# A change to a kernel

A Trainium2 kernel in raw Bass. Each change is traced through the code before it is run; then its result is given, and at the end why.

## The inputs

From the reference program:

~~~python
D_MODEL = 1024
BATCH = 1
SEQ = 512
DEPTH = 1
CHUNK = 64
N_MEM = 256
EPS = 1e-6
NEG_INF = -1e30
N_NORMS = 6
BRANCH_DIM = D_MODEL // 2
N_BRANCH = 3
HEAD_DIM = 64
A_Q_HEADS = BRANCH_DIM // HEAD_DIM
A_KV_HEADS = 2
A_GROUP = A_Q_HEADS // A_KV_HEADS
A_Q_DIM = A_Q_HEADS * HEAD_DIM
A_KV_DIM = A_KV_HEADS * HEAD_DIM
WINDOW = 128
WINDOW_CHUNKS = WINDOW // CHUNK
ATT_BLOCK = 128
SGU_CHUNK = 128
SGU_GROUPS = 4
SGU_DIM = BRANCH_DIM
SGU_GROUP_DIM = SGU_DIM // SGU_GROUPS
POOL_WINDOWS = (2, 4, 8, 16)
POOL_GROUPS = 4
POOL_DIM = BRANCH_DIM
POOL_GROUP_DIM = POOL_DIM // POOL_GROUPS
IN_SIZES = (A_Q_DIM, A_KV_DIM, A_KV_DIM, SGU_DIM, SGU_DIM, POOL_DIM, N_BRANCH * D_MODEL)
IN_DIM = A_Q_DIM + 2 * A_KV_DIM + 2 * SGU_DIM + POOL_DIM + N_BRANCH * D_MODEL
MEM_HEADS = 4
MEM_HEAD_DIM = 128
MEM_DIM = MEM_HEADS * MEM_HEAD_DIM
D_FF = 4 * D_MODEL
MLA_HEADS = 8
MLA_Q_RANK = 384
MLA_KV_RANK = 256
MLA_NOPE_DIM = 64
MLA_ROPE_DIM = 32
MLA_V_DIM = 64
FOX_HEADS = 8
def setup_inputs(seed=0):
    out = dict(first_inputs(seed))
    for name, value in second_inputs(seed + 1).items():
        if name != "x":
            out[name + "_2"] = value
    return out
def setup_inputs(seed=0):
    import zlib
    import numpy as np
    out = dict(_drawn_inputs(seed))
    spreads = {}
    factors = {'attn_sinks': 8.0,
     'b_ada_2': 8.0,
     'norm1_g_2': 8.0,
     'mla_qa_g_2': 8.0,
     'mla_kva_g_2': 8.0,
     'w_uq_2': 4.902,
     'mla_q_g_2': 8.0,
     'mla_k_g_2': 8.0,
     'fox_q_g_2': 8.0,
     'fox_k_g_2': 8.0,
     'b_f_2': 4.184,
     'norm2_g_2': 8.0}
    for name, (base, spread) in spreads.items():
        noise = np.random.default_rng([zlib.crc32(name.encode()), seed]).standard_normal(out[name].shape)
        drawn = base * np.exp(spread * noise) if base else spread * noise
        out[name] = __import__('jax').numpy.asarray(drawn.astype(out[name].dtype))
    for name, factor in factors.items():
        out[name] = (out[name] * factor).astype(out[name].dtype)
    return out
~~~

## The kernel

This version passes the check below. Parts that the changes do not touch are left out, as marked.

~~~python
import math
from contextlib import ExitStack
import numpy as np
import concourse.bass as bass
from concourse import mybir
F32 = mybir.dt.float32
U32 = mybir.dt.uint32
I32 = mybir.dt.int32
ALU = mybir.AluOpType
ACT = mybir.ActivationFunctionType
AX_X = mybir.AxisListType.X
P = 128
SEQ = 512
NT = SEQ // P
HALVES = 2
TH = NT // HALVES
W = TH * P
D = 1024
KB = D // P
N_MEM = 256
EPS = 1e-6
FAR = 1e30
FF_BLOCKS = 32
# ... lines 24 to 39 left out
PH = 2
# ... lines 41 to 63 left out
COLS = {}
_at = 0
for _name, _n in (("c", 8), ("g0", 8), ("g1", 8), ("g2", 8), ("g3", 8), ("g4", 8), ("g5", 8),
                  ("g_mem", 8), ("pool_scale", 4), ("qa_g", 3), ("kva_g", 2), ("norm1_g", 8)):
    COLS[_name] = slice(_at, _at + _n)
    _at += _n
N_COLS = _at
ROWS = {}
_at = 0
for _name, _n in (("sinks", 8), ("b_f", 8), ("mla_q_g", QK), ("mla_k_g", QK), ("fox_q_g", 64), ("fox_k_g", 64)):
    ROWS[_name] = slice(_at, _at + _n)
    _at += _n
N_ROWS = _at
CST = {"ident": slice(0, 128), "mask_band": slice(128, 384), "mask_causal": slice(384, 896),
       "inv_freq": slice(896, 912), "iota": slice(912, 944), "tri": slice(944, 1072), "nibble": slice(1072, 1104),
       "place": slice(1104, 1112), "group": slice(1112, 1128)}
N_CST = 1128
STREAM = (("sgu_v", 4), ("pool_c", 4), ("sgu_u", 4), ("v_attn", 1), ("q_attn", 4), ("k_attn", 1),
          ("gate0", 8), ("branch0", 4), ("gate1", 8), ("branch1", 4), ("gate2", 8), ("branch2", 4),
          ("out", 8), ("kv_mem_k", 4), ("kv_mem_v", 4), ("q_mem", 4), ("o_mem", 4), ("up", 32), ("down", 32),
          ("cq_ckv", 5), ("misc", 1), ("fox_v", 4), ("uq", 3), ("ukv", 2), ("fox_q", 4), ("fox_k", 4), ("o2", 8), ("pq", 16))
N_CHUNKS = sum(n for _, n in STREAM)
FIRST_CHUNK = {}
_at = 0
for _name, _n in STREAM:
    FIRST_CHUNK[_name] = _at
    _at += _n
ORDER = [list(range(N_CHUNKS)),
# ... lines 92 to 101 stand in the diff
    for _name, _n in OUTS:
        if _h and _name in ONCE:
            continue
        LIN[_h][_name] = _at
        _at += _n
    LIN[_h]["end"] = _at
# ... lines 108 to 119 stand in the diff
          "norm2", "up", "down", "norm3", "cq", "lat", "fox_qk", "turn", "mla", "fturn", "fox", "o2", "h2", "pq", "end")
MAGIC = 12582912.0
TWO_PI_A = 6.28125
TWO_PI_B = 0.0019350051879882812
TWO_PI_C = 2 * math.pi - TWO_PI_A - TWO_PI_B
class Steps:
    def __init__(self, eng, own):
        self.eng, self.own, self.count = eng, own, {}
    def __call__(self, ins, sem=None):
        sem = self.own if sem is None else sem
# ... lines 130 to 133 left out
class Pace:
    HEAD, BOTH, TAIL, BEHIND = 2.6, 3.6, 1.9, 6.0
    def __init__(self):
        self.mark, self.lin = {}, []
    def at(self, hf, stage, part=0.0):
# ... lines 139 to 141 left out
    def dot(self, n):
        if n >= HALF_ROWS:
            return math.inf
        first = self.mark[0, "pq"] + 12.0
# ... lines 146 to 150 left out
        last = HALF_ROWS - 1 - V_LAG
        return self.dot(V_LAG + min(i, last)) + max(i - last, 0) * self.TAIL + self.BEHIND
class Between:
    def __init__(self, work):
        self.work, self.next = work, next(work)
    def until(self, now):
        while self.next is not None and self.next <= now:
            self.next = next(self.work, None)
    def rest(self):
# ... lines 160 to 165 left out
    for hf in range(HALVES):
# ... lines 167 to 194 left out
def build(nc, T, out):
    plan = attention_plan()
    pace = Pace()
    with ExitStack() as ctx:
# ... lines 199 to 214 left out
        xT = region(X0, KB, W)
        hT = region(H0, KB, W)
        zT = region(Z0, KB, W)
        sqT = region(S0, KB, W)
# ... lines 219 to 237 left out
        kmT = region(F0, 4, N_MEM)
        vm = region(F0 + 1024, 2, 512)
        qmT = region(F0 + 4704, 4, W)
        ymT = region(F0 + 5728, 4, W)
        hid = region(F0, FF_BLOCKS, W)
# ... lines 243 to 262 left out
        mod = region(U0, 6, D)
        memT = region(U0 + 6144, KB, N_MEM)
# ... lines 265 to 274 left out
        gate2 = sb("gate2", [P, D])
        onehot = sb("onehot", [P, 2 * TOPK * TOPK])
        cand = sb("cand", [P, TOPK * TOPK])
        cols = sb("cols", [P, N_COLS])
        rows = sb("rows", [P, N_ROWS])
        cst = sb("cst", [P, N_CST])
        ones = sb("ones", [P, P])
# ... lines 282 to 298 left out
        mod_cols = sm(2 * KB)
# ... lines 300 to 322 left out
        def row_of(hf, s):
            return mod[:, 2 + s, :] if hf == 0 else rows_b[:, s, :]
# ... lines 325 to 328 left out
        kmT_d = nc.dram_tensor("kmT_d", (P, 4, N_MEM), F32).ap()
        vm_d = nc.dram_tensor("vm_d", (P, 2, 512), F32).ap()
        rows_d = nc.dram_tensor("rows_d", (1, 3 * D), F32).ap()
        x2_d = nc.dram_tensor("x2_d", (P, TH, D), F32).ap()
        psum_all = ctx.enter_context(nc.psum_tensor("bank", [P, 8 * 512], F32))
        psum = [psum_all[:, i * 512:(i + 1) * 512] for i in range(8)]
        turn_bank, y_bank = psum[4], psum[6:8]
        o_bank, pt_bank, s_bank = psum[0], (psum[1], psum[2]), (psum[3], psum[5])
        rbc = psum[5][:, 0:W]
        names = ("consts_in cols_in rows_in x_in mem_in sgu_in sgu_back cnt_in ada_b_in pos_in sub_in rows_back gn2_in mem_back mla_back fox_back "
# ... lines 339 to 345 stand in the diff
                 "u_used gl_ready w_ready idx_turned idxT_ready w_turned wide_ready v_used y_freed y_ready stored "
                 "act_own dve_own").split()
        S = {n: sem(n) for n in names}
        w_landed = [sem(f"w_landed{i}") for i in range(RING)]
        ada_landed = [sem(f"ada_landed{i}") for i in range(ADA_RING)]
        u_landed = [sem(f"u_landed{i}") for i in range(U_BUFS)]
        v_landed = [sem(f"v_landed{i}") for i in range(V_BUFS)]
        block = ctx.enter_context(nc.Block())
        @block.sync
        def _(sp):
            w = T["w_stream"]
            done = [0]
            def weights(hf, first, last):
                for c in ORDER[hf]:
                    if first <= c < last:
# ... lines 361 to 365 left out
            sp.dma_start(cols[:, :], T["cols"]).then_inc(S["cols_in"], 16)
            o2, pq = FIRST_CHUNK["o2"], FIRST_CHUNK["pq"]
            for hf in range(HALVES):
                if hf == 0:
                    weights(0, 0, o2 + RING - 1)
                else:
                    weights(1, 0, 4)
                    sp.wait_ge(S["lin_evacuated"], LIN[0]["end"])
                    sp.dma_start(region(Z0, 1024), T["sgu_rows"].to_broadcast([P, 1024])).then_inc(S["sgu_back"], 16)
# ... lines 375 to 377 left out
                    sp.wait_ge(S["lin_evacuated"], LIN[1]["out"])
                    sp.wait_ge(S["mem_saved"], 32)
                    sp.dma_start(kmT, kmT_d).then_inc(S["mem_back"], 16)
                    sp.dma_start(vm, vm_d).then_inc(S["mem_back"], 16)
                    weights(1, FIRST_CHUNK["out"] + RING + 1, FIRST_CHUNK["fox_v"])
                    sp.wait_ge(S["lin_evacuated"], LIN[1]["down"] + KB)
# ... lines 384 to 398 left out
                else:
                    sp.wait_ge(S["rows_saved"], 16)
                    sp.dma_start(region(F0 + 2048, 3 * D), rows_d.to_broadcast([P, 3 * D])).then_inc(S["rows_back"], 16)
                sp.dma_start(sub_keys, T["sub_keys"]).then_inc(S["sub_in"], 16)
                if hf == 0:
                    sp.wait_ge(S["lin_evacuated"], LIN[0]["o2"])
                    sp.dma_start(xT, T["xT"][1]).then_inc(S["x_in"], 16)
# ... lines 406 to 419 left out
        def _(gp):
            gp.memset(ones[:, :], 1.0).then_inc(S["ones_ready"], 1)
            gp.memset(eps[:, :], EPS).then_inc(S["ones_ready"], 1)
            gp.memset(w_wide[:, :], 0.0).then_inc(S["wide_zero"], 1)
            gp.memset(region(U0, 6 * D), 0.0).then_inc(S["acc_zero"], 1)
            gp.dma_start(memT, T["memT"]).then_inc(S["mem_in"], 16)
            gp.dma_start(region(Z0, 1024), T["sgu_rows"].to_broadcast([P, 1024])).then_inc(S["sgu_in"], 16)
            gp.dma_start(w_pool, T["w_pool"]).then_inc(S["sgu_in"], 16)
            gp.dma_start(w_spT, T["w_spT"]).then_inc(S["sgu_in"], 16)
            gp.dma_start(inv_cnt[:, :, :].rearrange("p a b -> p (a b)"), T["inv_cnt"].to_broadcast([P, 4 * POOL_PAD])).then_inc(S["cnt_in"], 16)
            gp.dma_start(rows[:, :], T["rows"].to_broadcast([P, N_ROWS])).then_inc(S["rows_in"], 16)
            gp.dma_start(pos_i[:, :], T["positions"]).then_inc(S["pos_in"], 16)
            gp.wait_ge(S["acc_zero"], 1)
            gp.dma_start(mod[0:1, :, :].rearrange("p a b -> p (a b)"), T["b_ada"]).then_inc(S["ada_b_in"], 16)
            for p in range(48):
                if p >= ADA_RING:
                    gp.wait_ge(S["ada_used"], p - ADA_RING + 1)
                k, s = p // 6, p % 6
                gp.dma_start(ada_ring[:, p % ADA_RING, :], T["w_ada"][k * P:(k + 1) * P, s * D:(s + 1) * D]).then_inc(ada_landed[p % ADA_RING], 16)
            gp.wait_ge(S["lin_evacuated"], LIN[0]["cq"])
            gp.dma_start(mod[:, 0, :], T["norm2_g"].to_broadcast([P, D])).then_inc(S["gn2_in"], 16)
            gp.wait_ge(S["gain2_ready"], 1)
            gp.dma_start(rows_d, mod[0:1, 2:5, :].rearrange("p a b -> p (a b)")).then_inc(S["rows_saved"], 16)
# ... lines 443 to 480 left out
        def _(pe):
# ... lines 482 to 484 left out
            clock = [0.0]
            experts_now = [None]
            mm = pe.matmul
            EARLY, LATE, FIRST = 4.0, 5.0, 4.0
            def tick(us):
                clock[0] += us
                if experts_now[0] is not None:
                    experts_now[0].until(clock[0] - LATE)
            def fill():
                if experts_now[0] is not None:
                    experts_now[0].until(clock[0] + EARLY)
# ... lines 496 to 506 left out
            def bank():
                n = lin[0] - 3
                if n > 0:
                    pe.wait_ge(S["lin_evacuated"], n)
                lin[0] += 1
                return psum[(lin[0] - 1) % 4]
            def results(ins, n=1):
                ins.then_inc(S["lin_ready"], n)
                pace.lin += [clock[0]] * n
            def linear_fm(src, n_chunks, kb=KB, first_wait=None):
                for c in range(n_chunks):
                    w = take()
                    for m in range(KB // kb):
                        b = bank()
                        for k in range(kb):
                            if first_wait is not None and c == 0 and m == 0:
                                first_wait(k)
                            last = mmw(b[:, 0:W], w[:, (m * kb + k) * P:(m * kb + k + 1) * P], src[:, k, :],
                                       start=k == 0, stop=k == kb - 1)
                        results(last)
                    release[0] += 1
                    tick(3.55)
            def tok_chunks(banks, src, c0, c1, n_chunks, width, kb=KB, first_wait=None):
                for c in range(c0, c1):
                    w = take()
                    for kk in range(kb // n_chunks):
                        k = c * (kb // n_chunks) + kk
                        if first_wait is not None:
                            first_wait(k)
                        for t in range(TH):
                            last = mmw(banks[t][:, 0:width], src[:, k, t * P:(t + 1) * P], w[:, kk * width:(kk + 1) * width],
                                       start=k == 0, stop=k == kb - 1)
                    release[0] += 1
                    tick(3.55)
                return last
            def linear_tok(src, n_chunks, width, kb=KB, first_wait=None):
                banks = [bank() for _ in range(TH)]
                results(tok_chunks(banks, src, 0, n_chunks, n_chunks, width, kb, first_wait), TH)
            norms = [0]
# ... lines 546 to 582 stand in the diff
            def attend(hf, kind, each, q_of, k_of, v_of):
                units, dv, ends = plan[hf, kind]["units"], plan[hf, kind]["dv"], plan[hf, kind]["ends"]
                n = len(units)
                pe.wait_ge(S["lin_evacuated"], lin[0])
                def turned_room(r):
                    if r >= 2:
                        pe.wait_ge(S["pt_copied"], r - 1)
                for i in range(n + 6):
                    if i < n:
# ... lines 592 to 596 left out
                        mm(s_bank[u % 2][:, 0:nk], q_of(x), k_of(x, b0 * P, nk), start=True, stop=True).then_inc(S["s_ready"], 1)
                        if i == 1:
                            fill()
# ... lines 600 to 676 left out
            def dense(hf):
# ... lines 678 to 681 left out
                if hf == 0:
# ... lines 683 to 685 left out
                    tok_chunks(banks, x0T, 0, 2, 4, 512, first_wait=x0_block)
                    pe.wait_ge(S["ones_ready"], 2)
                    sums(KB, b=b_sums)
                    results(tok_chunks(banks, x0T, 2, 4, 4, 512, first_wait=x0_block), TH)
# ... lines 690 to 692 left out
                    linear_fm(hT, 4, first_wait=h_block)
                else:
                    linear_tok(hT, 4, 512, first_wait=h_block)
# ... lines 696 to 704 left out
                pe.wait_ge(S["q_zero"], hf + 1)
                if hf:
                    pe.wait_ge(S["prev_ready"], 1)
# ... lines 708 to 714 left out
                for g in range(4):
                    b = bank()
                    for t in range(TH):
                        last = mm(b[:, t * P:(t + 1) * P], vS[:, t, g * P:(g + 1) * P], w_spT[:, g, :], start=True, stop=True)
                    results(last)
                pe.wait_ge(S["pooled_ready"], 4 * (hf + 1))
                for g in range(4):
                    b = bank()
                    results(mm(b[:, 0:W], w_pool[:, g, :], cT[:, g, POOL_PAD:], start=True, stop=True))
                tick(4.0)
                for n, y in enumerate((yaT, uT, ycT)):
                    mark(f"branch{n}")
                    linear_fm(hT, 8)
                    if n == 1:
                        pe.wait_ge(S["yb_ready"], 4 * (hf + 1))
                    if n == 2:
                        pe.wait_ge(S["lin_evacuated"], LIN[hf]["pooled"] + 4)
                    linear_fm(y, 4, kb=4)
                mark("out")
# ... lines 734 to 750 stand in the diff
                       lambda x: qmT[:, x["h"], x["tl"] * P:(x["tl"] + 1) * P],
                       lambda x, k0, nk: kmT[:, x["h"], 0:nk],
                       lambda x, b: vm[:, b, x["h"] * P:(x["h"] + 1) * P])
# ... lines 754 to 779 stand in the diff
                for m in range(KB):
                    b = bank()
                    for q in range(4):
                        w = take()
                        for k in range(KB):
                            last = mmw(b[:, 0:W], w[:, k * P:(k + 1) * P], hid[:, q * KB + k, :],
                                       start=q == 0 and k == 0, stop=q == 3 and k == KB - 1)
                        release[0] += 1
# ... lines 788 to 795 stand in the diff
                sums(3)
                sums(2, first=3)
                banks = [bank() for _ in range(TH)]
                tok_chunks(banks, hT, 0, 2, 4, 512)
                spread()
                results(tok_chunks(banks, hT, 2, 4, 4, 512), TH)
                spread()
                h_seen[0] += KB
                mark("lat")
                def linear_latent(first, nb, width):
                    ws = []
                    for half in range(2):
                        banks = [bank() for _ in range(TH)]
                        for k in range(nb):
                            if half == 0:
                                ws.append(take())
                            for t in range(TH):
                                last = mmw(banks[t][:, 0:width], cqT[:, first + k, t * P:(t + 1) * P],
                                           ws[k][:, half * width:(half + 1) * width], start=k == 0, stop=k == nb - 1)
                        results(last, TH)
                    release[0] += nb
                    tick(nb * 3.3)
                pe.wait_ge(S["cqn_ready"], 5 * hf + 3)
                linear_latent(0, 3, 384)
                pe.wait_ge(S["cqn_ready"], 5 * hf + 5)
# ... lines 821 to 900 left out
                pe.wait_ge(S["lin_evacuated"], LIN[hf]["pq"])
                pe.wait_ge(S["sub_in"], 16 * (hf + 1))
                def key_scores(h):
                    pe.wait_ge(S["lin_evacuated"], LIN[hf]["pq"] + ((2, 6)[h] if h < 2 else 4 * h))
# ... lines 905 to 924 left out
        def _(ac):
# ... lines 926 to 932 left out
            def evac(dst, func=ACT.Copy, width=512, rows_=P, src=None, **kw):
                b = ready()
                s = b[0:rows_, 0:width] if src is None else src(b)
                ac.activation(dst, s, func, **kw).then_inc(S["lin_evacuated"], 1)
            def squares(src_of, nb, wait=None, sq=sqT):
                for k in range(nb):
                    if wait is not None:
                        wait(k)
                    ac.activation(sq[:, k, :], src_of(k), ACT.Square).then_inc(S["sq_ready"], 1)
            norms = [0]
            def norm_std(width, std=std):
                norms[0] += 1
                b = ready(between=False)
                if norms[0] > 1:
                    ac.wait_ge(S["diag_ready"], norms[0] - 1)
                ac.activation(std, b[:, 0:TH], ACT.Sqrt, scale=1.0 / width, bias=eps[:, 0:1]).then_inc(S["lin_evacuated"], 1)
            def attend(hf, kind, dst):
                units, ends = plan[hf, kind]["units"], plan[hf, kind]["ends"]
                n = len(units)
                for i in range(n + 6):
                    until(hf, kind, i / (n + 6))
                    if i < n:
# ... lines 955 to 960 left out
                        ac.activation(probs[:, u % 3, 0:nk], s_bank[u % 2][:, 0:nk], ACT.Exp, scale=-1.0,
                                      bias=neg_m[:, pr, x["h"]:x["h"] + 1],
# ... lines 963 to 966 left out
                    if 2 <= i <= n + 1:
# ... lines 968 to 973 left out
                        ac.activation(probsT[:, u % 2, 0:nk], pt_bank[x["r"] % 2][:, 0:nk], ACT.Copy).then_inc(S["pt_copied"], 1)
                    if i in ends:
                        x = ends[i]
                        ac.wait_ge(S["pt_ready"], x["ro"] + 1)
                        ac.activation(dst[:, 0:4, x["tl"] * P:(x["tl"] + 1) * P],
                                      pt_bank[x["ro"] % 2][:, :].rearrange("p (a b) -> p a b", a=4), ACT.Copy).then_inc(S["pt_copied"], 1)
# ... lines 980 to 986 left out
            def widen(h):
# ... lines 988 to 995 left out
                ac.activation(w_wide[:, lo:lo + PER_HEAD * step].rearrange("p (i w) -> p i w", i=PER_HEAD)[:, :, 0:P]
                              .rearrange("p i (s c) -> p i s c", s=N_CG)[:, :, :, 0:GT],
                              turn_bank[:, at_:at_ + P].rearrange("p (s i a) -> p i s a", s=N_CG, i=PER_HEAD),
                              ACT.Copy).then_inc(S["wide_ready"], 1)
# ... lines 1000 to 1010 left out
            experts_now = Between(experts())
            def until(hf, stage, part=0.0):
                if hf:
                    experts_now.until(pace.at(hf, stage, part))
            def dense(hf):
                if hf == 0:
                    ac.dma_start(xT, T["xT"][0]).then_inc(S["x_in"], 16)
# ... lines 1018 to 1023 left out
                    ac.activation(silu_c, cols[:, COLS["c"]], ACT.Sigmoid).then_inc(S["sig_c"], 1)
# ... lines 1025 to 1042 left out
                ac.activation(std, rstd, ACT.Sqrt, scale=1.0 / 512, bias=eps[:, 0:1]).then_inc(S["vstd_ready"], 1)
                for t in range(TH):
                    evac(v1[:, 1 + t, :], width=P)
                until(hf, "qkv", 0.2)
                for j in range(4):
                    b = ready()
                    ac.activation(q1T[0:64, j, :], b[0:64, 0:W], ACT.Copy, scale=-0.125)
                    ac.activation(q1T[64:128, 4 + j, :], b[64:128, 0:W], ACT.Copy, scale=-0.125).then_inc(S["lin_evacuated"], 1)
                evac(k1T[:, P:], width=W)
                until(hf, "band")
                attend(hf, "band", yaT)
                for g in range(4):
                    evac(spT[:, g, :], width=W)
                for g in range(4):
                    evac(ycT[:, g, :], width=W, scale=cols[:, COLS["pool_scale"]][:, g:g + 1])
                for n in range(3):
                    if n == 0:
                        ac.wait_ge(S["yb_ready"], 4 * (hf + 1))
                    else:
                        ac.wait_ge(S["merged_ready"], 3 * KB * hf + KB * n)
                    for k in range(KB):
                        until(hf, f"branch{n}", k / 12)
                        evac(gates[:, k, :], ACT.Sigmoid, width=W)
# ... lines 1066 to 1087 stand in the diff
                    ac.wait_ge(S["lin_evacuated"], lin[0])
                    ac.dma_start(kmT_d, kmT).then_inc(S["mem_saved"], 16)
# ... lines 1090 to 1121 stand in the diff
                    b = ready()
                    ac.activation(sqT[:, k, :], b[:, 0:W], ACT.Square).then_inc(S["sq_ready"], 1)
                    ac.activation(cqT[:, k, :], b[:, 0:W], ACT.Copy).then_inc(S["lin_evacuated"], 1)
                for t in range(TH):
                    evac(misc_tok[:, t, :], width=40)
                norm_std(384)
                norm_std(256)
                until(hf, "cq", 0.7)
                for t in range(TH):
                    evac(v_fox[:, t, :])
                ac.wait_ge(S["fl_arg"], hf + 1)
                ac.activation(fl_b, fl_b, ACT.Exp, scale=-1.0).then_inc(S["fl_exp"], 1)
                ac.wait_ge(S["fl_exp"], 2 * hf + 1)
                ac.activation(fl_b, fl_b, ACT.Ln, bias=ones[:, 0:1]).then_inc(S["fl_exp"], 1)
# ... lines 1136 to 1139 left out
                def tok_squares(n, src, width):
                    if n >= 1:
                        ac.wait_ge(S["tok_ss"], 4 * hf + n)
                    ac.wait_ge(S["lin_evacuated"], lin[0])
                    ac.activation(sq_tok[:, 0:TH * HEADS * width].rearrange("p (a d) -> p a d", d=width), src, ACT.Square)\
                      .then_inc(S["tok_std"], 1)
                def tok_std(n, width):
                    ac.wait_ge(S["tok_ss"], 4 * hf + n + 1)
                    ac.activation(r_tok, ss_tok, ACT.Sqrt, scale=1.0 / width, bias=eps[:, 0:1]).then_inc(S["tok_std"], 1)
# ... lines 1149 to 1182 left out
                if hf == 0:
                    ac.wait_ge(S["lin_evacuated"], lin[0])
# ... lines 1185 to 1193 left out
                if hf == 0:
                    ac.wait_ge(S["lin_evacuated"], lin[0])
# ... lines 1196 to 1208 left out
                for t in range(TH):
# ... lines 1210 to 1213 left out
                    ac.activation(o2_tok[:, t, :], x_tok[:, t, :], ACT.Square, accum_out=std[:, t:t + 1]).then_inc(S["h2_sq"], 1)
                    ac.wait_ge(S["h2_sq"], g + 1)
                    ac.activation(rstd[:, t:t + 1], std[:, t:t + 1], ACT.Sqrt, scale=1.0 / D, bias=eps[:, 0:1]).then_inc(S["h2_std"], 1)
# ... lines 1217 to 1233 left out
                assert lin[0] == LIN[hf]["end"]
            for hf in range(HALVES):
                dense(hf)
            ac.wait_ge(S["lin_evacuated"], LIN[1]["end"])
            for t in range(TH):
                for half in range(2):
                    ac.activation(psum[2 * t + half][:, :], h2_b[:, t, half * 512:(half + 1) * 512], ACT.Copy).then_inc(S["h2_copied"], 1)
            experts_now.rest()
        @block.vector
        def _(ve):
            st = Steps(ve, S["dve_own"])
            norms = [0]
            def evacuated(n):
                experts_now.until(pace.lin[n - 1])
                ve.wait_ge(S["lin_evacuated"], n)
            def spread(sums_out, std=std, rstd=rstd):
                norms[0] += 1
                ve.wait_ge(S["lin_evacuated"], sums_out + 1)
                st(ve.reciprocal(rstd, std))
                st(ve.tensor_tensor(diag[:, :, :], ident.unsqueeze(1).to_broadcast([P, TH, P]),
                                    rstd.unsqueeze(2).to_broadcast([P, TH, P]), ALU.mult), S["diag_ready"])
                ve.wait_ge(S["rbc_ready"], norms[0])
            def scale_blocks(dst, src, gain, nb, sem_):
                for k in range(nb):
                    st(ve.scalar_tensor_tensor(dst[:, k, :], src[:, k, :], gain[:, k:k + 1], rbc, ALU.mult, ALU.mult), sem_)
            def add_squares(hf, name):
                for k in range(KB - 1):
                    ve.wait_ge(S["sq_ready"], SQUARES[hf][name] + k + 1)
# ... lines 1262 to 1272 stand in the diff
                    ada(ada_done[0])
                    ada_done[0] += 1
            def ada(a):
                s = a % 6
                if a == 0:
                    ve.wait_ge(S["ada_b_in"], 16)
                if s == 0:
                    st(ve.tensor_copy(c_now, silu_c[:, a // 6:a // 6 + 1]))
                ve.wait_ge(ada_landed[a % ADA_RING], 16 * (a // ADA_RING + 1))
                st(ve.scalar_tensor_tensor(mod[:, s, :], ada_ring[:, a % ADA_RING, :], c_now[:, 0:1], mod[:, s, :],
                                           ALU.mult, ALU.add), S["ada_used"])
            def attend(hf, kind):
# ... lines 1285 to 1288 left out
                for i in range(n + 5):
                    until(hf, kind, i / (n + 6))
                    if i < n:
# ... lines 1292 to 1298 left out
                        if kind == "band":
                            st(ve.tensor_tensor_reduce(out=s[:, 0:nk], in0=s[:, 0:nk], in1=cst[:, CST["mask_band"]][:, 256 - nk:256],
                                                       scale=1.0, scalar=3.0e38, op0=ALU.add, op1=ALU.min, accum_out=mx[:, pr, h:h + 1]))
# ... lines 1302 to 1328 left out
            def route(n):
# ... lines 1330 to 1333 left out
                ve.wait_ge(S["lin_evacuated"], LIN[hf]["pq"] + ks_out(h, t % TH) + 1)
# ... lines 1335 to 1387 left out
            def weigh(k):
                ve.wait_ge(S["gate_exp"], k + 1)
                g3 = gate_w[:, k % 2, :].rearrange("p (h s) -> p h s", h=PH)
# ... lines 1391 to 1447 left out
            experts_now = Between(experts())
            BEHIND = dict.fromkeys(("band", "mem", "lat", "fox_qk", "turn", "mla", "fturn", "fox"), 10.0)
            def until(hf, stage, part=0.0):
                if hf:
                    experts_now.until(pace.at(hf, stage, part) - BEHIND.get(stage, 0.0))
            def dense(hf):
# ... lines 1454 to 1468 left out
                else:
                    ve.wait_ge(S["lin_evacuated"], LIN[0]["end"])
# ... lines 1471 to 1473 left out
                    st(ve.tensor_copy(v1[:, 0, :], v_prev[:, :]), S["prev_ready"])
# ... lines 1475 to 1483 left out
                for t in range(TH):
                    evacuated(lin["sgu_v"] + t + 1)
                    sq = region(S0 + 2048 + 512 * t, 512)
# ... lines 1487 to 1526 left out
                for g in range(4):
                    evacuated(lin["sp"] + g + 1)
                    sp = spT[:, g, :].rearrange("p (t i) -> p t i", t=TH)
                    st(ve.tensor_tensor(sp, sp, b_sp_row[:, g, :].unsqueeze(1).to_broadcast([P, TH, P]), ALU.add))
                    st(ve.tensor_tensor(uT[:, g, :], uT[:, g, :], spT[:, g, :], ALU.mult), S["yb_ready"])
                for n in range(3):
# ... lines 1533 to 1535 left out
                    for k in range(KB):
                        until(hf, f"branch{n}", (8 + k / 2) / 12)
                        evacuated(lin[f"branch{n}"] + k + 1)
                        if n == 0:
                            st(ve.tensor_tensor(merged[:, k, :], gates[:, k, :], sqT[:, k, :], ALU.mult), S["merged_ready"])
                        else:
                            st(ve.tensor_tensor(sqT[:, k, :], gates[:, k, :], sqT[:, k, :], ALU.mult))
# ... lines 1543 to 1579 stand in the diff
                    a3 = ang.rearrange("p (t n) -> p t n", t=NT)
                    st(ve.tensor_tensor(a3, pos_f.unsqueeze(2).to_broadcast([P, NT, ROPE_HALF]),
                                        cst[:, CST["inv_freq"]].unsqueeze(1).to_broadcast([P, NT, ROPE_HALF]), ALU.mult))
                    st(ve.tensor_scalar(turns, ang, 1.0 / (2 * math.pi), MAGIC, ALU.mult, ALU.add))
                    st(ve.tensor_scalar(turns, turns, -MAGIC, None, ALU.add))
                    for part in (TWO_PI_A, TWO_PI_B, TWO_PI_C):
                        st(ve.scalar_tensor_tensor(ang, turns, -part, ang, ALU.mult, ALU.add))
                    lim = 3.1415925
                    st(ve.tensor_scalar(sin_t, ang, lim, -lim, ALU.min, ALU.max))
                    st(ve.tensor_scalar(cos_t, ang, math.pi / 2, None, ALU.add))
                    st(ve.tensor_scalar(turns, cos_t, math.pi, -2 * math.pi, ALU.is_gt, ALU.mult))
                    st(ve.tensor_tensor(cos_t, cos_t, turns, ALU.add))
# ... lines 1592 to 1595 left out
                spread(lin["ss_latent"])
                for k in range(3):
                    st(ve.scalar_tensor_tensor(cqT[:, k, :], cqT[:, k, :], cols[:, COLS["qa_g"]][:, k:k + 1], rbc,
                                               ALU.mult, ALU.mult), S["cqn_ready"])
                spread(lin["ss_latent"] + 1)
                for k in range(2):
                    st(ve.scalar_tensor_tensor(cqT[:, 3 + k, :], cqT[:, 3 + k, :], cols[:, COLS["kva_g"]][:, k:k + 1], rbc,
# ... lines 1603 to 1623 left out
                def rotate(src):
                    x1, x2 = src[:, :, :, 64:80], src[:, :, :, 80:96]
# ... lines 1626 to 1705 left out
def lay_out(i):
# ... lines 1707 to 1732 left out
    cols = np.concatenate([col(g("c_2")[0])] + [col(gn[k]) for k in range(6)] +
# ... lines 1734 to 1771 left out
~~~

## The check

Each version is built for the chip and then run in the instruction-level simulator with its race detector on. The run must end, and the outputs must be finite and agree with the reference within bounds. A version can fail by a data race, a semaphore race, a deadlock, NaN or inf, wrong values, a read of memory that it has not written, or a refusal by the build. The simulator fills memory that was never written with NaN and refuses most reads of bytes that still belong to an earlier tile.

## Change 1, to the kernel above

~~~diff
--- before.py
+++ after.py
@@ -92,10 +92,12 @@
          [c for c in range(N_CHUNKS) if not FIRST_CHUNK["kv_mem_k"] <= c < FIRST_CHUNK["q_mem"]]]
 OUTS = (("ss0", 1), ("sgu_v", 2), ("ss_mem", 1), ("pool_c", 4), ("sgu_u", 4), ("v_attn", 2), ("q_attn", 4), ("k_attn", 1), ("sp", 4), ("pooled", 4),
         ("gate0", 8), ("branch0", 8), ("gate1", 8), ("branch1", 8), ("gate2", 8), ("branch2", 8), ("out", 8), ("ss1", 1),
-        ("kv_mem_k", 4), ("ss2", 1), ("kv_mem_v", 2), ("q_mem", 4), ("o_mem", 8), ("ss3", 1), ("mod_cols", 1), ("ss4", 1), ("mod_rows", 8), ("up", 32), ("down", 8), ("ss5", 1), ("ss6", 1),
+        ("kv_mem_k", 4), ("kv_mem_v", 2), ("q_first", 2), ("ss2", 1), ("q_mem", 2), ("o_mem", 8), ("ss3", 1), ("mod2", 2), ("mod3", 2), ("mod4", 2),
+        ("up_first", 2), ("ss4", 1), ("up", 30), ("down", 8), ("ss5", 1), ("mod_cols", 1), ("mod5", 2), ("ss6", 1),
         ("cq", 5), ("misc", 2), ("ss_latent", 2), ("fox_v", 2), ("uq", 4), ("ukv", 4), ("fox_q", 2), ("fox_k", 2), ("fcum", 1),
         ("kT", 4), ("qT", 4), ("fkT", 4), ("fqT", 4), ("x_tok", 4), ("o2", 4), ("ss_next", 1), ("h2T", 4), ("pq", 32))
-ONCE = ("ss0", "ss_mem", "kv_mem_k", "kv_mem_v", "mod_cols", "mod_rows", "ss_next")
+ONCE = ("ss0", "ss_mem", "kv_mem_k", "kv_mem_v", "mod_cols", "mod2", "mod3", "mod4", "mod5", "ss_next")
+FIRST_OUTS = 2
 LIN = [{}, {}]
 _at = 0
 for _h in range(HALVES):
@@ -108,12 +110,14 @@
 SQUARES = [{}, {}]
 _at = 0
 for _h in range(HALVES):
-    for _name, _n in (("x0", 8), ("mem", 8), ("z1", 8), ("x1", 8), ("z2", 8), ("x2", 8), ("z3", 8), ("x3", 8), ("latent", 5), ("next", 8)):
+    for _name, _n in (("x0", 8), ("mem", 8), ("z1", 8), ("x1", 4), ("z2", 8), ("x2", 4), ("z3", 8), ("x3", 4), ("latent", 5), ("next", 8)):
         if _h and _name in ("x0", "mem", "next"):
             continue
         SQUARES[_h][_name] = _at
         _at += _n
-ADDED = {key: n + 1 for n, key in enumerate(((0, "z1"), (0, "z2"), (0, "z3")))}
+ADDED = {(h, name): 5 * h + n + 1 for h in range(HALVES) for n, name in enumerate(("z1", "x1", "z2", "x2", "z3"))}
+def out_at(lin, first, rest, k):
+    return lin[first] + k if k < FIRST_OUTS else lin[rest] + k - FIRST_OUTS
 def ks_out(h, t):
     return (2 if h == 0 else 4 * h + 4 if h < HEADS - 1 else 4 * h + 2) + t
 STAGES = ("norm0", "sgu", "qkv", "band", "sp", "branch0", "branch1", "branch2", "out", "norm1", "q_mem", "mem", "o_mem",
@@ -339,7 +343,7 @@
                  "vfox_back x2_back mem_saved kv_saved mla_saved rows_saved x2_saved "
                  "w_used x0_ready lin_ready lin_evacuated sq_ready sq_added diag_ready rbc_ready h_ready mem_ready "
                  "ones_ready acc_zero sig_c x_ready silu_ready v_sq_ready vstd_ready vs_ready wsp_ready yb_ready pooled_ready "
-                 "q_zero prev_ready merged_ready hid_ready ada_used cqn_ready "
+                 "q_zero prev_ready merged_ready qm_ready hid_scaled hid_ready mod_ready ada_used cqn_ready "
                  "s_ready neg_ready p_ready pt_ready pt_copied av_done o_normed sink_arg sink_exp "
                  "fl_arg fl_exp fl_ready ext_ready trig_arg trig_ready gain2_ready tok_sq tok_ss tok_std tok_ready "
                  "h2_sq h2_std h2_ready h2_copied x2_ready routed e_ready gate_arg gate_exp wide_zero "
@@ -546,37 +550,40 @@
             sq_seen = [0]
             def sums_of_added(hf, name):
                 b = bank()
-                for k in (0, KB - 1):
-                    pe.wait_ge(S["sq_ready"], SQUARES[hf][name] + KB)
-                    if k == 0:
-                        pe.wait_ge(S["sq_added"], ADDED[hf, name])
+                n, other = (KB, KB - 1) if name[0] == "z" else (KB // 2, 1)
+                pe.wait_ge(S["sq_ready"], SQUARES[hf][name] + n)
+                pe.wait_ge(S["sq_added"], ADDED[hf, name])
+                for k in (0, other):
                     for t in range(TH):
                         last = mm(b[:, t:t + 1], sqT[:, k, t * P:(t + 1) * P], ones[:, 0:1],
-                                  start=k == 0 and t == 0, stop=k == KB - 1, skip_group_check=True)
-                sq_seen[0] += KB
+                                  start=k == 0 and t == 0, stop=k == other, skip_group_check=True)
+                sq_seen[0] += n
                 results(last)
-            def sums(nb, first=0, sq=sqT, b=None):
+            def sums(nb, first=0, sq=sqT, b=None, each=1):
                 b = bank() if b is None else b
                 for k in range(nb):
-                    sq_seen[0] += 1
+                    if k % each == 0:
+                        sq_seen[0] += 1
                     pe.wait_ge(S["sq_ready"], sq_seen[0])
                     for t in range(TH):
                         last = mm(b[:, t:t + 1], sq[:, first + k, t * P:(t + 1) * P], ones[:, 0:1],
                                   start=k == 0 and t == 0, stop=k == nb - 1, skip_group_check=True)
                 results(last)
-            def spread():
+            def spread(may_fill=False):
                 norms[0] += 1
-                fill()
+                if may_fill:
+                    fill()
                 pe.wait_ge(S["diag_ready"], norms[0])
                 mm(rbc, ones[:, :], diag[:, :, :], start=True, stop=True).then_inc(S["rbc_ready"], 1)
-            def norm(added=None):
-                if added in ADDED:
-                    sums_of_added(*added)
-                else:
-                    sums(KB)
-                spread()
-                clock[0] += 8.0
+            def norm(hf, name):
+                sums_of_added(hf, name)
+                spread(True)
+                clock[0] += 6.0
                 fill()
+            def mod_row(s):
+                for half in range(2):
+                    b = bank()
+                    results(mm(b[:, :], ones[:, :], mod[:, s, half * 512:(half + 1) * 512], start=True, stop=True))
             h_seen = [0]
             def h_block(k):
                 pe.wait_ge(S["h_ready"], h_seen[0] + k + 1)
@@ -734,17 +741,24 @@
                 pe.wait_ge(S["merged_ready"], 3 * KB * (hf + 1))
                 linear_fm(merged, 8)
                 mark("norm1")
-                norm((hf, "z1"))
-                if hf == 0:
+                if hf == 0:
+                    sums_of_added(hf, "z1")
                     pe.wait_ge(S["mem_ready"], KB)
-                    linear_fm(memT, 4)
-                norm()
-                if hf == 0:
+                    linear_fm(memT, 1)
+                    spread()
+                    linear_fm(memT, 3)
                     linear_tok(memT, 4, 512)
+                else:
+                    norm(hf, "z1")
                 mark("q_mem")
-                linear_fm(hT, 4, first_wait=h_block)
+                linear_fm(hT, FIRST_OUTS, first_wait=h_block)
+                sums_of_added(hf, "x1")
+                linear_fm(hT, 1)
+                spread()
+                linear_fm(hT, 1)
                 h_seen[0] += KB
                 mark("mem")
+                pe.wait_ge(S["qm_ready"], 4 * (hf + 1))
                 if hf:
                     pe.wait_ge(S["mem_back"], 32)
                 attend(hf, "mem", 2.2,
@@ -754,26 +768,21 @@
                 mark("o_mem")
                 linear_fm(ymT, 4, kb=4)
                 mark("norm2")
-                norm((hf, "z2"))
-                if hf == 0:
+                if hf == 0:
+                    sums_of_added(hf, "z2")
                     pe.wait_ge(S["ada_used"], 48)
-                    b = bank()
-                    for j in range(2 * KB):
-                        last = mm(b[:, j:j + 1], mod[:, 0:2, :].rearrange("p a b -> p (a b)")[:, j * P:(j + 1) * P], ones[:, 0:1],
-                                  start=True, stop=True)
-                    results(last)
-                    sums(KB)
-                    for s in range(2, 6):
-                        if s == 4:
-                            spread()
-                        for half in range(2):
-                            b = bank()
-                            results(mm(b[:, :], ones[:, :], mod[:, s, half * 512:(half + 1) * 512], start=True, stop=True))
-                    tick(8.0)
+                    mod_row(2)
+                    spread()
+                    mod_row(3)
+                    mod_row(4)
                 else:
-                    norm()
+                    norm(hf, "z2")
                 mark("up")
-                linear_fm(hT, 32, first_wait=h_block)
+                linear_fm(hT, FIRST_OUTS, first_wait=h_block)
+                sums_of_added(hf, "x2")
+                linear_fm(hT, 1)
+                spread()
+                linear_fm(hT, 32 - FIRST_OUTS - 1)
                 h_seen[0] += KB
                 mark("down")
                 pe.wait_ge(S["hid_ready"], FF_BLOCKS * (hf + 1))
@@ -788,8 +797,18 @@
                         tick(3.55)
                     results(last)
                 mark("norm3")
-                norm((hf, "z3"))
-                norm()
+                norm(hf, "z3")
+                if hf == 0:
+                    b = bank()
+                    for j in range(2 * KB):
+                        last = mm(b[:, j:j + 1], mod[:, 0:2, :].rearrange("p a b -> p (a b)")[:, j * P:(j + 1) * P], ones[:, 0:1],
+                                  start=True, stop=True)
+                    results(last)
+                    mod_row(5)
+                sums(KB, each=2)
+                spread(True)
+                clock[0] += 6.0
+                fill()
                 mark("cq")
                 linear_fm(hT, 5, first_wait=h_block)
                 linear_tok(hT, 1, 40)
@@ -1066,22 +1085,30 @@
                     for k in range(KB):
                         until(hf, f"branch{n}", (8 + k / 2) / 12)
                         evac(sqT[:, k, :], width=W)
-                def z_evac(k):
+                def z_evac(k, gain):
                     b = ready()
                     ac.activation(sqT[:, k, :], b[:, 0:W], ACT.Square).then_inc(S["sq_ready"], 1)
-                    ac.activation(zT[:, k, :], b[:, 0:W], ACT.Copy).then_inc(S["lin_evacuated"], 1)
-                def residual_squares(k):
-                    squares(lambda b: xT[:, b, :], KB, wait=lambda b: ac.wait_ge(S["x_ready"], KB * (3 * hf + k) + b + 1))
+                    ac.activation(zT[:, k, :], b[:, 0:W], ACT.Copy, scale=cols[:, COLS[gain]][:, k:k + 1]).then_inc(S["lin_evacuated"], 1)
+                def residual_pair(n, j, gain=None):
+                    ac.wait_ge(S["x_ready"], KB // 2 * (3 * hf + n) + j + 1)
+                    if gain is not None:
+                        for k in (2 * j, 2 * j + 1):
+                            ac.activation(hT[:, k, :], xT[:, k, :], ACT.Copy, scale=cols[:, COLS[gain]][:, k:k + 1]).then_inc(S["h_ready"], 1)
+                    ac.activation(sqT[:, 2 * j:2 * j + 2, :], xT[:, 2 * j:2 * j + 2, :], ACT.Square).then_inc(S["sq_ready"], 1)
+                def mod_row(s):
+                    for half in range(2):
+                        evac((gate2[:, half * 512:(half + 1) * 512] if s == 5 else mod[:, s, half * 512:(half + 1) * 512]))
                 ac.wait_ge(S["merged_ready"], 3 * KB * (hf + 1))
                 for k in range(KB):
                     until(hf, "out", k / KB)
-                    z_evac(k)
+                    z_evac(k, "g1")
                 norm_std(D)
                 if hf == 0:
-                    for j in range(4):
-                        evac(kmT[:, j, :], width=N_MEM)
-                residual_squares(0)
-                norm_std(D)
+                    evac(kmT[:, 0, :], width=N_MEM)
+                for j in range(KB // 2):
+                    residual_pair(0, j, "g2")
+                    if hf == 0 and j < 3:
+                        evac(kmT[:, j + 1, :], width=N_MEM)
                 if hf == 0:
                     for j in range(2):
                         evac(vm[:, j, :])
@@ -1090,32 +1117,50 @@
                     ac.dma_start(vm_d, vm).then_inc(S["mem_saved"], 16)
                 until(hf, "q_mem")
                 for j in range(4):
+                    if j == FIRST_OUTS:
+                        norm_std(D)
                     evac(qmT[:, j, :], width=W, scale=-1.0 / math.sqrt(128))
                 attend(hf, "mem", ymT)
                 for k in range(KB):
                     until(hf, "o_mem", k / KB)
-                    z_evac(k)
+                    z_evac(k, "g3")
                 until(hf, "norm2")
                 norm_std(D)
                 if hf == 0:
-                    evac(mod_cols, width=2 * KB)
-                residual_squares(1)
-                norm_std(D)
-                if hf == 0:
-                    for s in range(2, 6):
-                        for half in range(2):
-                            evac((gate2[:, half * 512:(half + 1) * 512] if s == 5 else mod[:, s, half * 512:(half + 1) * 512]))
+                    mod_row(2)
+                for j in range(KB // 2):
+                    residual_pair(1, j, "g4")
+                    if hf == 0 and j in (0, 2):
+                        mod_row(3 + j // 2)
                 if hf == 0:
                     ac.wait_ge(S["mem_saved"], 32)
+                def square_hid(k):
+                    ac.wait_ge(S["hid_scaled"], FF_BLOCKS * hf + k + 1)
+                    ac.activation(hid[:, k, :], hid[:, k, :], ACT.Square).then_inc(S["hid_ready"], 1)
+                behind = 5
                 for k in range(FF_BLOCKS):
                     until(hf, "up", k / FF_BLOCKS)
+                    if k == FIRST_OUTS:
+                        norm_std(D)
                     evac(hid[:, k, :], ACT.Relu, width=W)
+                    if k >= behind:
+                        square_hid(k - behind)
+                for k in range(FF_BLOCKS - behind, FF_BLOCKS):
+                    square_hid(k)
                 for k in range(KB):
                     until(hf, "down", k / KB)
-                    z_evac(k)
+                    z_evac(k, "g5")
                 norm_std(D)
-                residual_squares(2)
+                for j in range(KB // 2):
+                    residual_pair(2, j)
+                    if hf == 0 and j == 2:
+                        evac(mod_cols, width=2 * KB)
+                if hf == 0:
+                    mod_row(5)
                 norm_std(D)
+                for k in range(KB):
+                    ac.wait_ge(S["mod_ready"], KB * hf + k + 1)
+                    ac.activation(hT[:, k, :], hT[:, k, :], ACT.Identity, bias=mod_cols[:, k:k + 1]).then_inc(S["h_ready"], 1)
                 until(hf, "cq")
                 for k in range(5):
                     until(hf, "cq", k / 10)
@@ -1262,11 +1307,19 @@
                     if k:
                         st(ve.tensor_tensor(sqT[:, 0, :], sqT[:, 0, :], sqT[:, k, :], ALU.add),
                            S["sq_added"] if k == KB - 2 else None)
-            def residual(gain, sums_out):
+            def add_pairs(hf, name):
+                for j in range(KB // 2):
+                    ve.wait_ge(S["sq_ready"], SQUARES[hf][name] + j + 1)
+                    if j:
+                        st(ve.tensor_tensor(sqT[:, 0:2, :], sqT[:, 0:2, :], sqT[:, 2 * j:2 * j + 2, :], ALU.add),
+                           S["sq_added"] if j == KB // 2 - 1 else None)
+            def residual(sums_out):
                 spread(sums_out)
-                for k in range(KB):
-                    st(ve.scalar_tensor_tensor(zT[:, k, :], zT[:, k, :], gain[:, k:k + 1], rbc, ALU.mult, ALU.mult))
-                    st(ve.tensor_tensor(xT[:, k, :], xT[:, k, :], zT[:, k, :], ALU.add), S["x_ready"])
+                r = rbc.unsqueeze(1).to_broadcast([P, 2, W])
+                for j in range(KB // 2):
+                    k2 = slice(2 * j, 2 * j + 2)
+                    st(ve.tensor_tensor(zT[:, k2, :], zT[:, k2, :], r, ALU.mult))
+                    st(ve.tensor_tensor(xT[:, k2, :], xT[:, k2, :], zT[:, k2, :], ALU.add), S["x_ready"])
             ada_done = [0]
             def ada_to(n):
                 while ada_done[0] < n:
@@ -1543,37 +1596,37 @@
                             st(ve.tensor_tensor(merged[:, k, :], merged[:, k, :], sqT[:, k, :], ALU.add), S["merged_ready"])
                 if hf == 0:
                     ada_to(42)
-                if (hf, "z1") in ADDED:
-                    add_squares(hf, "z1")
+                add_squares(hf, "z1")
                 until(hf, "out", 0.95)
-                residual(cols[:, COLS["g1"]], lin["ss1"])
+                residual(lin["ss1"])
+                add_pairs(hf, "x1")
+                evacuated(lin["ss2"] + 1)
                 spread(lin["ss2"])
-                scale_blocks(hT, xT, cols[:, COLS["g2"]], KB, S["h_ready"])
+                for j in range(4):
+                    evacuated(out_at(lin, "q_first", "q_mem", j) + 1)
+                    st(ve.tensor_tensor(qmT[:, j, :], qmT[:, j, :], rbc, ALU.mult), S["qm_ready"])
                 if hf == 0:
                     ada_to(48)
                 until(hf, "mem")
                 attend(hf, "mem")
-                if (hf, "z2") in ADDED:
-                    add_squares(hf, "z2")
+                add_squares(hf, "z2")
                 until(hf, "norm2")
-                residual(cols[:, COLS["g3"]], lin["ss3"])
+                residual(lin["ss3"])
+                add_pairs(hf, "x2")
+                evacuated(lin["ss4"] + 1)
                 spread(lin["ss4"])
-                scale_blocks(hT, xT, cols[:, COLS["g4"]], KB, S["h_ready"])
                 for k in range(FF_BLOCKS):
                     until(hf, "up", (k + 1) / FF_BLOCKS)
-                    evacuated(lin["up"] + k + 1)
-                    st(ve.tensor_tensor(hid[:, k, :], hid[:, k, :], hid[:, k, :], ALU.mult), S["hid_ready"])
-                if (hf, "z3") in ADDED:
-                    add_squares(hf, "z3")
+                    evacuated(out_at(lin, "up_first", "up", k) + 1)
+                    st(ve.tensor_tensor(hid[:, k, :], hid[:, k, :], rbc, ALU.mult), S["hid_scaled"])
+                add_squares(hf, "z3")
                 until(hf, "norm3")
-                residual(cols[:, COLS["g5"]], lin["ss5"])
+                residual(lin["ss5"])
                 if hf == 0:
                     evacuated(lin["mod_cols"] + 1)
                     st(ve.scalar_tensor_tensor(mod_cols[:, KB:], mod_cols[:, KB:], 1.0, cols[:, COLS["norm1_g"]], ALU.add, ALU.mult))
                 spread(lin["ss6"])
-                for k in range(KB):
-                    st(ve.scalar_tensor_tensor(hT[:, k, :], xT[:, k, :], mod_cols[:, KB + k:KB + k + 1], rbc, ALU.mult, ALU.mult))
-                    st(ve.tensor_scalar(hT[:, k, :], hT[:, k, :], mod_cols[:, k:k + 1], None, ALU.add), S["h_ready"])
+                scale_blocks(hT, xT, mod_cols[:, KB:], KB, S["mod_ready"])
                 if hf == 0:
                     ve.wait_ge(S["pos_in"], 16)
                     st(ve.tensor_copy(pos_f, pos_i[:, :]))
~~~

### Trace

1. Inventory, in the diff's order.
 - `OUTS`: new order after `ss1`, with `q_first`, `mod2`..`mod5` and `up_first`; `ONCE` is extended.
 - `SQUARES`: `x1`, `x2`, `x3` shrink from 8 to 4. `ADDED` covers z1, x1, z2, x2, z3 in both halves. `out_at` is new.
 - Semaphores: `qm_ready`, `hid_scaled`, `mod_ready` added.
 - PE: `sums_of_added`, `sums(each=)`, `spread(may_fill)`, `norm`, `mod_row`; the norm1, q_mem, norm2, up and norm3 sequences change.
 - ACT: z gains move into `z_evac`; `residual_pair` writes hT and sqT; `square_hid` lags by 5; the hT bias is added on ACT.
 - DVE: `add_pairs`, paired `residual`, scaling of qmT and hid by `rbc` (psum[5]), `scale_blocks` into `mod_ready`.

2. Is the arithmetic the same? `z_evac` squares the raw bank before the gain, so the std is unchanged, and z·gain·rbc is the old product. hT = x·g2 without rstd goes through the q matmul. rstd belongs to a token, which is the free axis of `qmT[:, j, :]`, so the later multiply by `rbc` is the normalisation. For `up`, relu(a)·r squared equals relu(a·r) squared, since r is positive. At norm3, x·mod·rbc and then Identity with `bias=mod_cols[:, k:k+1]` is the old sum.

3. Output order, half 0. PE: sums z1, kmT block 0, kmT 1-3, vm 2, q 0-1, sums x1, q 2, q 3. ACT: `norm_std`, kmT 0, kmT 1-3 after pairs 0-2, vm 2, q 0-1, `norm_std` at j = 2, q 2-3. The table reads ss1, 4, 2, 2, ss2, 2, so all agree. Norm2: ss3, mod2, mod3 after pair 0, mod4 after pair 2, up 0-1, ss4, 30 more; PE does 2 + 1 + 29 = 32. Norm3: ss5, mod_cols after pair 2, mod5 after pair 3, ss6. Half 1 drops the ONCE entries on every side. `out_at` gives q_first+0, +1, then q_mem+0, +1, matching.

4. Square counts. z1 takes 8 and x1 takes 4: `add_pairs` waits base+1..base+4 and increments `sq_added` at j = 3. The PE waits for base+4 and the added count, then reads blocks 0 and 1, which hold all pair sums. `ADDED` is 1..5 in half 0 and 6..10 in half 1; DVE makes five increments per half. x3 uses `sums(KB, each=2)`: `sq_seen` rises at k = 0, 2, 4, 6, which is 4. Latent follows with 5 singles. These close.

5. Can the bank rotation stall norm1 in half 0? `spread()` comes after one kmT block. DVE needs ss1 evacuated and its diag; ACT does `norm_std` with no dependence on x. The PE then writes rbc, DVE raises `x_ready`, and ACT runs pair 0, then kmT 1. The PE's later `bank()` waits name evacuations that depend only on this rbc. In norm2, mod3's evacuation follows pair 0, and `spread()` precedes `mod_row(3)`. No cycle.

6. `x_ready` falls to 4 per residual. ACT waits `KB // 2 * (3 * hf + n) + j + 1`: first 1, last 24; DVE makes 12 per half. Other users of this semaphore in left-out lines cannot be checked.

7. Overwrites of hT. `residual_pair` writes hT while the gate matmuls or the q matmuls might read it. The z outputs that precede each residual come from later matmuls, which complete in program order, and ACT has consumed their `lin_ready`. At norm3 DVE writes hT after ss6 is evacuated, so `up` is over. ACT then waits `mod_ready` per block before rewriting in place, and only that step raises `h_ready`.

8. `h_ready` now has increments from two engines. Norm0 on DVE precedes the residual that ACT waits for, and half 1's norm0 follows the evacuation of `ss_next`. Each threshold can be met by one set of increments only.

9. sqT. ACT's pair write follows `x_ready`, which follows ss1's evacuation and so the PE's reads of blocks 0 and 7. DVE's adds are complete before `sq_added`. The next `z_evac` comes after ss2's output was taken by ACT. Ordered.

10. PSUM bank 5. `rbc` now stays in use during q_mem and up. The linear banks are 0-3. Mem attention uses psum[5] as `s_bank[1]`, but the PE first waits `pe.wait_ge(S["qm_ready"], 4 * (hf + 1))`, the last DVE read of rbc. After up, the next write of rbc needs a `diag_ready` that follows all 32 multiplies on DVE. The Trainium skill's "PSUM" page makes any two engines in one bank and quadrant an error; here they are separated. Each DVE multiply has one PSUM input, the paired one through a broadcast, which respects the one-PSUM-input rule.

11. hid. ACT evacuates k, DVE waits `out_at(...) + 1` and raises `hid_scaled`, and ACT squares k−5 at k = 5..31, then 27..31. At k = 5 ACT needs block 0 scaled, which needs ss4 (taken at k = 2) and rbc (PE, after block 2). Reachable. The PE waits `FF_BLOCKS * (hf + 1)`, satisfied by ACT's 32.

12. mod lives longer: rows 0, 1 and 5 are read at norm3. gp overwrites row 0 only after `LIN[0]["cq"]`, past mod_cols. `ada_used` 48 was already waited for by the PE at norm2. mod_cols is evacuated by ACT, scaled by DVE after `evacuated(lin["mod_cols"] + 1)`, and read by ACT behind `mod_ready`. Overlays of U0 inside left-out lines are not visible. `mod_row` halves are disjoint, and each is evacuated after its own matmul.

13. Interleaved expert work, half 1. Could a missing `fill()` leave DVE waiting on PE expert work? At ss2 stamped c, DVE issues expert work up to c; the PE reaches `spread()` having issued up to about c + 3.55 − 5 = c − 1.45. The same shape stands at `merged_ready`: a branch result stamped c, one tick, then a wait without fill. ACT reaches q 2, stamped c, without needing the new diag, so it catches up.

14. A tighter place is the end of up. ACT stays in `square_hid(31)` after expert work up to roughly block 31's stamp, while DVE runs `until(hf, "up", 32/32)`, about 3.55 later. A DVE expert item in that window that needs an ACT item from the same window would hang. The expert schedule is left out, so this stays a possibility, not a finding.

15. Weighing up. Counts, output order, rbc lifetime and overwrites close on printed lines. The riskiest new access is DVE's reading psum[5] before mem attention reuses it, closed by the `qm_ready` wait. The remaining doubt is a hang through the unseen expert pacing or an unseen `x_ready` threshold. The forecast is a pass.

Verdict before the run: it passes the check (chance of passing: 76 in 100).

### Result

The version deadlocked.

~~~text
DeadlockException: Deadlock detected!
simulate(): machine quiescent with 11 timeline(s) still parked — deadlock:
  Core 0: DVE waits for ACT, ACT waits for DVE.
  Core 0: DVE is stuck at I-17257 (TensorTensor, kernel.py:1308): sq_ready (Sem127) is 91 and must be >= 92. ACT I-13892 (Activation, kernel.py:1090) would add 1, but comes 1 instruction after I-13890, where ACT is stuck; 14 more instructions would add to it.
  Core 0: ACT is stuck at I-13890 (Activation, kernel.py:1005): u_used (Sem183) is 152 and must be >= 160. DVE I-20368 (ISA, kernel.py:1439) would add 1, but comes 11 instructions after I-17257, where DVE is stuck; 359 more instructions would add to it.
  Core 0: PE is stuck at I-9730 (EventSemaphore, just before kernel.py:662): v_landed0 (Sem217) is 240 and must be >= 256. PL I-2090 (DMACopy, kernel.py:448) would add 16, but comes 9 instructions after I-2073, where PL is stuck; 45 more instructions would add to it.
  Core 0: SP is stuck at I-685 (DMACopy, kernel.py:368): w_used (Sem
~~~

## Trying a fix

DVE, in `add_squares`, needs `sq_ready` at 92 and reads 91. Half 1's z3 starts at 89, so this is the third square of `down`. ACT owes it but sits in expert work, needing `u_used` at 160 with 152 counted; the next increment is DVE's, 11 instructions past its wait. PE's `v_landed0` wait also hangs, through PL. The SP part is cut. ACT and PE pace expert work through `down`; calling `add_squares` in both halves makes DVE wait for half 1's squares before `until(hf, "norm3")`, with no pacing between them. A repair can release DVE's expert work up to each square's time before its wait. z1 and z2 share the slip. Advancing all expert work first would also work, but would delay `sq_added` behind work PE may not yet have filled.

~~~diff
--- before.py
+++ after.py
@@ -1302,6 +1302,7 @@
                 for k in range(nb):
                     st(ve.scalar_tensor_tensor(dst[:, k, :], src[:, k, :], gain[:, k:k + 1], rbc, ALU.mult, ALU.mult), sem_)
-            def add_squares(hf, name):
+            def add_squares(hf, name, stage):
                 for k in range(KB - 1):
+                    until(hf, stage, (k + 1) / KB)
                     ve.wait_ge(S["sq_ready"], SQUARES[hf][name] + k + 1)
                     if k:
@@ -1597,5 +1598,5 @@
                 if hf == 0:
                     ada_to(42)
-                add_squares(hf, "z1")
+                add_squares(hf, "z1", "out")
                 until(hf, "out", 0.95)
                 residual(lin["ss1"])
@@ -1610,5 +1611,5 @@
                 until(hf, "mem")
                 attend(hf, "mem")
-                add_squares(hf, "z2")
+                add_squares(hf, "z2", "o_mem")
                 until(hf, "norm2")
                 residual(lin["ss3"])
@@ -1620,5 +1621,5 @@
                     evacuated(out_at(lin, "up_first", "up", k) + 1)
                     st(ve.tensor_tensor(hid[:, k, :], hid[:, k, :], rbc, ALU.mult), S["hid_scaled"])
-                add_squares(hf, "z3")
+                add_squares(hf, "z3", "down")
                 until(hf, "norm3")
                 residual(lin["ss5"])
~~~

Before waiting for square k, DVE now advances its expert work to `(k + 1) / KB` of the stage, at least the k / KB that ACT uses; in `down` that is also the output's stamp. No count or buffer changes. The risk is expert work needing PE items not yet issued when PE waits for `sq_added`, or a later hang after norm3. The existing branch loop runs DVE equally close to PE's unfilled `merged_ready` wait, so a pass is likely. Chance of passing: 77 in 100.

The patched version passed the check.

The run confirms that expert pacing inside `add_squares` removes the deadlock; the three call sites were not tested apart (the first run hung only after it had passed half 1's z1 and z2 waits), and the version was not run on a chip. It cures the fault and keeps the change. DVE's adds in half 1 now queue behind due expert work. That ACT's stuck line is expert work, and that `(k + 1) / KB` equals the stamp in `down`, rest on left-out lines. That advancing all expert work first would also work was not run: in `norm` the PE waits for `sq_added` before it calls `fill()`, so DVE expert work that needs PE items not yet issued there could deadlock, not merely delay `sq_added`.

## Why change 1 failed

An engine's stream is in order: an instruction that another engine needs must not stand behind a wait on that engine's later work. The code's own pattern is DVE's `until(hf, "up", (k + 1) / FF_BLOCKS)` before each wait. Before the change, `if (hf, "z3") in ADDED` held only for half 0, so half 1 skipped these waits; the change drops that test on DVE and calls `add_squares` in both halves. They are real semaphore waits, so a chip would hang too (not run).

The trace in hindsight. Step 4 stopped too early. Its counts are right, and the patched version keeps them, but after "These close" it never walked `add_squares` in half 1, where the call was new. It took for granted that DVE could wait there for seven ACT squares in a row (`range(KB - 1)`). The printed code shows ACT calling `until(hf, "down", k / KB)` before each `z_evac`, while the DVE loop held no `until` and no `evacuated`.

Step 14 raised the right kind of fault but at the end of `up`, and in the reverse direction: there DVE is ahead and needs ACT. It did not go on to the next DVE line. Step 13 looked mainly at DVE against PE and left out the ACT and DVE pair in the z loops. Step 15 therefore kept the pacing hang as a mere doubt and passed the version.

To carry over. When a loop of waits on one engine is newly enabled in a phase where side work is interleaved by a clock, check that, before each wait, it has issued all of its own side work that the other engine needs to reach the awaited instruction, and that this side work needs nothing that stands behind a wait on this engine's later work. Matching counts do not show this.
